# A change to a kernel

A Trainium2 kernel in Tile. Each change is traced through the code before it is run; then its result is given, and at the end why.

## The inputs

From the reference program:

~~~python
D_MODEL = 1024
BATCH = 1
SEQ = 512
DEPTH = 1
CHUNK = 64
EPS = 1e-6
LRU_WIDTH = D_MODEL
LRU_HEADS = 8
LRU_HEAD_DIM = LRU_WIDTH // LRU_HEADS
LRU_CONV = 4
LRU_C = 8.0
CONV_WIDTH = D_MODEL
CONV_GROUPS = 8
CONV_K = 3
N_BRANCHES = 2
IN_COLS = 2 * LRU_WIDTH + 3 * CONV_WIDTH + N_BRANCHES * D_MODEL
PEER_HEADS = 8
PEER_NKEYS = 128
PEER_N = PEER_NKEYS * PEER_NKEYS
PEER_DKEY = 256
PEER_HALF = PEER_DKEY // 2
PEER_TOPK = 16
PEER_BLOCK = 128
kernel_name = "hybrid_rglru_shortconv_peer"
_drawn_inputs = setup_inputs
def setup_inputs(seed: int = 0) -> dict:
    key = jax.random.key(seed)
    ks = jax.random.split(key, 20)
    f = jnp.float32
    L = DEPTH
    def nrm(k, shape, scale):
        return jax.random.normal(k, shape, f) * scale
    x = nrm(ks[0], (BATCH, SEQ, D_MODEL), 1.0)
    norm1_g = 1.0 + nrm(ks[1], (L, D_MODEL), 0.02)
    w_in = nrm(ks[2], (L, D_MODEL, IN_COLS), D_MODEL ** -0.5)
    conv_a_w = nrm(ks[3], (L, LRU_CONV, LRU_WIDTH), LRU_CONV ** -0.5)
    conv_a_b = nrm(ks[4], (L, LRU_WIDTH), 0.01)
    w_a = nrm(ks[5], (L, LRU_HEADS, LRU_HEAD_DIM, LRU_HEAD_DIM), LRU_HEAD_DIM ** -0.5)
    b_a = nrm(ks[6], (L, LRU_WIDTH), 0.01)
    w_x = nrm(ks[7], (L, LRU_HEADS, LRU_HEAD_DIM, LRU_HEAD_DIM), LRU_HEAD_DIM ** -0.5)
    b_x = nrm(ks[8], (L, LRU_WIDTH), 0.01)
    a_init = jax.random.uniform(ks[9], (L, LRU_WIDTH), f, 0.9, 0.999)
    sig = a_init ** (1.0 / LRU_C)
    lru_lambda = jnp.log(sig) - jnp.log1p(-sig)
    conv_b_w = nrm(ks[10], (L, CONV_K, CONV_WIDTH), CONV_K ** -0.5)
    w_out = nrm(ks[11], (L, D_MODEL, D_MODEL), D_MODEL ** -0.5)
    norm2_g = 1.0 + nrm(ks[12], (L, D_MODEL), 0.02)
    peer_wq = nrm(ks[13], (L, D_MODEL, PEER_HEADS * PEER_DKEY), D_MODEL ** -0.5)
    peer_subkeys = nrm(ks[14], (L, PEER_HEADS, 2, PEER_NKEYS, PEER_HALF), PEER_HALF ** -0.5)
    peer_u = nrm(ks[15], (L, PEER_N, D_MODEL), D_MODEL ** -0.5)
    peer_v = nrm(ks[16], (L, PEER_N, D_MODEL), PEER_HEADS ** -0.5)
    final_g = 1.0 + nrm(ks[17], (D_MODEL,), 0.02)
    return {"x": x, "norm1_g": norm1_g, "w_in": w_in, "conv_a_w": conv_a_w, "conv_a_b": conv_a_b,
            "w_a": w_a, "b_a": b_a, "w_x": w_x, "b_x": b_x, "lru_lambda": lru_lambda,
            "conv_b_w": conv_b_w, "w_out": w_out, "norm2_g": norm2_g, "peer_wq": peer_wq,
            "peer_subkeys": peer_subkeys, "peer_u": peer_u, "peer_v": peer_v, "final_g": final_g}
def setup_inputs(seed=0):
    import zlib
    import numpy as np
    out = dict(_drawn_inputs(seed))
    spreads = {}
    factors = {'b_a': 51.297, 'b_x': 38.198, 'final_g': 8.238}
    for name, (base, spread) in spreads.items():
        noise = np.random.default_rng([zlib.crc32(name.encode()), seed]).standard_normal(out[name].shape)
        drawn = base * np.exp(spread * noise) if base else spread * noise
        out[name] = __import__('jax').numpy.asarray(drawn.astype(out[name].dtype))
    for name, factor in factors.items():
        out[name] = (out[name] * factor).astype(out[name].dtype)
    return out
~~~

## The kernel

This version passes the check below.

~~~python
from contextlib import ExitStack, contextmanager
import concourse.bass as bass
import concourse.tile as tile
from concourse import mybir
from concourse.masks import make_identity
from concourse._compat import with_exitstack
F32 = mybir.dt.float32
F32R = mybir.dt.float32r
F16 = mybir.dt.float16
I32 = mybir.dt.int32
U32 = mybir.dt.uint32
AF = mybir.ActivationFunctionType
ALU = mybir.AluOpType
AX = mybir.AxisListType
P = 128
S = 512
D = 1024
KD = D // P
NTT = S // P
HEADS = 8
TOPK = 16
NKEY = 128
NDT = NTT - 1
TD = NDT * P
EPS = 1e-6
LRU_C = 8.0
GSC = 16384.0
NEG = -3.0e38
CROWS = [16 // (a + 1) for a in range(16)]
NC = sum(CROWS)
CGROUPS = [(0, 1, 16), (1, 1, 8), (2, 1, 5), (3, 1, 4), (4, 1, 3), (5, 3, 2), (8, 8, 1)]
OC = 8
AHEAD = 6
SPILL = 54
OB = 2
HST = (0, 0, 0, 0) + (1,) * 13 + (1, 1, 1, 1, 1, 1)
HB = (6, 6, 8)
HPRE = 2
HPRO = 2
HPRO2 = 1
GSTEP = (1, 0)
OPOOL = ()
SB = 3
RB = 7
GTAIL = 0.5
LATE = 2
GLEFT = 3
GR = 3
TWO = ("xa", "xc", "cv", "hh", "yb", "gga", "sma")
@with_exitstack
def tile_block(ctx: ExitStack, tc: tile.TileContext, x, w_in, vecs, w_ax, w_out, n2row, w_q, skT,
               uT, u_tab, v_tab, frow, out, dbg=None):
    nc = tc.nc
    sync, act, dve, pool, pe = nc.sync, nc.scalar, nc.vector, nc.gpsimd, nc.tensor
    const = ctx.enter_context(tc.tile_pool(name="const", bufs=1))
    strm = ctx.enter_context(tc.tile_pool(name="strm", bufs=1))
    ps = ctx.enter_context(tc.tile_pool(name="ps", bufs=1, space=bass.MemoryType.PSUM))
    dram = ctx.enter_context(tc.tile_pool(name="dram", bufs=1, space=bass.MemoryType.DRAM))
    def ps_a(name):
        return ps.tile([P, 512], F32, tag="a", name=name, bufs=2)
    def ps_b(name):
        return ps.tile([P, 512], F32, tag="b", name=name, bufs=6)
    ident = const.tile([P, P], F32, name="ident")
    make_identity(nc, ident)
    vec = const.tile([P, 13, KD], F32, name="vec")
    one = const.tile([P, 1], F32, name="one")
    dve.memset(one, 1.0)
    act.activation(one, one, AF.Sqrt)
    x2d = dram.tile([NTT, P, D], F32, name="x2d")
    def dump(name, ap):
        if dbg is not None and name in dbg:
            sync.dma_start(dbg[name], ap)
    def load(src, name, nsub=None):
        raw = strm.tile([P, D], F32, tag="raw", name=f"raw_{name}", bufs=RB)
        dst = raw if nsub is None else raw.rearrange("p (a b) -> p a b", a=nsub)
        sync.dma_start(dst, src)
        return raw
    def split(raw, name, lo_eng):
        hi = strm.tile([P, D], F32R, tag="hi", name=f"hi_{name}", bufs=SB)
        lo = strm.tile([P, D], F32R, tag="lo", name=f"lo_{name}", bufs=SB)
        act.activation(hi, raw, AF.Copy)
        lo_eng.tensor_tensor(lo, raw, hi, op=ALU.subtract)
        return hi, lo
    def load_split(src, name, lo_eng, nsub=None):
        return split(load(src, name, nsub), name, lo_eng)
    def sumsq(src, dst, pl, name):
        junk = pl.tile([P, D], F32, tag="junk", name=f"nj_{name}", bufs=1)
        act.activation(junk[:, :src.shape[1]], src, AF.Square, accum_out=dst)
    def rstd_of(ss, pl, name):
        n = ss.shape[1]
        ms, y, w = [pl.tile([P, n], F32, tag=f"nst{n}{m}", name=f"nst{m}_{name}", bufs=2) for m in range(3)]
        dve.tensor_scalar(ms, ss, 1.0 / D, EPS, op0=ALU.mult, op1=ALU.add)
        act.activation(y, ms, AF.Sqrt)
        dve.reciprocal(y, y)
        dve.tensor_tensor(w, y, y, op=ALU.mult)
        dve.tensor_tensor(w, w, ms, op=ALU.mult)
        dve.tensor_scalar(w, w, -0.5, 1.5, op0=ALU.mult, op1=ALU.add)
        dve.tensor_tensor(y, y, w, op=ALU.mult)
        return y
    def norm_scale(pl, rs, name):
        xns = []
        xa_ = pl.tile([P, NTT, D], F32, tag="mh", name=name, bufs=1)
        for t in range(NTT):
            xn = xa_[:, t, :]
            if t % 2 == 0:
                dve.tensor_scalar(xn, xs[t], rs[:, t:t + 1], None, op0=ALU.mult)
            else:
                act.activation(xn, xs[t], AF.Copy, scale=rs[:, t:t + 1])
            xns.append(xn)
        return xns
    def transpose_split(srcs, g_row, hi, lo, name):
        n = len(srcs) * P
        pts = [(ps_a if k < 2 else ps_b)(f"pt_{name}_{k}") for k in range(KD)]
        for t, s_ in enumerate(srcs):
            for k in range(KD):
                pe.transpose(pts[k][:, t * P:(t + 1) * P], s_[:, k * P:(k + 1) * P], ident)
        for k in range(KD):
            g = vec[:, g_row, k:k + 1]
            act.activation(hi[:, k, :], pts[k][:, :n], AF.Copy, scale=g)
            dve.scalar_tensor_tensor(lo[:, k, :], pts[k][:, :n], g, hi[:, k, :], op0=ALU.mult, op1=ALU.subtract)
    def mm3(pt, wh, wl, xh, xl, ks, start=True, stop=True):
        n = len(ks)
        for m, k in enumerate(ks):
            pe.matmul(pt, wh(k), xh(k), start=start and m == 0, stop=False)
            pe.matmul(pt, wh(k), xl(k), start=False, stop=False)
            pe.matmul(pt, wl(k), xh(k), start=False, stop=stop and m == n - 1)
    a1h = const.tile([P, KD, S], F32R, name="a1h")
    a1l = const.tile([P, KD, S], F32R, name="a1l")
    with ExitStack() as fctx:
        fp = fctx.enter_context(tc.tile_pool(name="fp", bufs=1))
        xs = []
        for t in range(NTT):
            xt = fp.tile([P, D], F32, name=f"x{t}")
            sync.dma_start(xt, x[t * P:(t + 1) * P, :])
            xs.append(xt)
        sync.dma_start(vec, vecs)
        ss1 = fp.tile([P, NTT], F32, name="ss1")
        for t in range(NTT):
            sumsq(xs[t], ss1[:, t:t + 1], fp, f"n1_{t}")
        transpose_split(norm_scale(fp, rstd_of(ss1, fp, "n1"), "xn"), 11, a1h, a1l, "n1")
        ml = fp.tile([P, KD, S], F32R, name="ml")
        sp = fp.tile([P, KD], F32, name="sp")
        lam = vec[:, 7, :]
        ab = fp.tile([P, KD], F32, name="sp_ab")
        y = fp.tile([P, KD], F32, name="sp_y")
        z = fp.tile([P, KD], F32, name="sp_z")
        z2 = fp.tile([P, KD], F32, name="sp_z2")
        q = fp.tile([P, KD], F32, name="sp_q")
        act.activation(ab, lam, AF.Abs)
        act.activation(y, ab, AF.Exp, scale=-1.0)
        dve.tensor_scalar(z, y, 2.0, None, op0=ALU.add)
        dve.reciprocal(z, z)
        dve.tensor_tensor(z, z, y, op=ALU.mult)
        dve.tensor_tensor(z2, z, z, op=ALU.mult)
        dve.tensor_scalar(q, z2, 1.0 / 19, 1.0 / 17, op0=ALU.mult, op1=ALU.add)
        for m in (15, 13, 11, 9, 7, 5, 3, 1):
            dve.tensor_tensor(q, q, z2, op=ALU.mult)
            dve.tensor_scalar(q, q, 1.0 / m, None, op0=ALU.add)
        dve.tensor_tensor(q, q, z, op=ALU.mult)
        dve.tensor_scalar(ab, lam, -1.0, 0.0, op0=ALU.mult, op1=ALU.max)
        dve.scalar_tensor_tensor(sp, q, 2.0, ab, op0=ALU.mult, op1=ALU.add)
        dve.tensor_scalar(sp, sp, LRU_C / 2.0, None, op0=ALU.mult)
        mh = fp.tile([P, KD, S], F32R, tag="mh", name="mh", bufs=1)
        def tmp(name, shape=None, dt=F32):
            tag = name.split("_")[0]
            return fp.tile(shape or [P, S], dt, tag=tag, name=name, bufs=2 if tag in TWO else 1)
        def section(s, c):
            hi, lo = load_split(w_in[s * KD + c], f"in{s}_{c}", dve)
            pt = ps_a(f"pin{s}_{c}") if s % 2 else ps_b(f"pin{s}_{c}")
            mm3(pt, lambda k: hi[:, k * P:(k + 1) * P], lambda k: lo[:, k * P:(k + 1) * P],
                lambda k: a1h[:, k, :], lambda k: a1l[:, k, :], range(KD))
            return pt
        def v(row, c):
            return vec[:, row, c:c + 1]
        for c in range(KD):
            pxa = section(0, c)
            xa = tmp(f"xa_{c}", [P, S + 3])
            dve.memset(xa[:, 0:3], 0.0)
            act.activation(xa[:, 3:], pxa, AF.Copy)
            xc = tmp(f"xc_{c}")
            dve.tensor_scalar(xc, xa[:, 0:S], v(0, c), v(4, c), op0=ALU.mult, op1=ALU.add)
            for j in range(1, 4):
                dve.scalar_tensor_tensor(xc, xa[:, j:j + S], v(j, c), xc, op0=ALU.mult, op1=ALU.add)
            xch = tmp(f"xch_{c}", dt=F32R)
            xcl = tmp(f"xcl_{c}", dt=F32R)
            act.activation(xch, xc, AF.Copy)
            dve.tensor_tensor(xcl, xc, xch, op=ALU.subtract)
            wax = tmp(f"wax_{c}", [P, 2, P])
            sync.dma_start(wax, w_ax[c])
            waxh = tmp(f"waxh_{c}", [P, 2, P], F32R)
            waxl = tmp(f"waxl_{c}", [P, 2, P], F32R)
            act.activation(waxh, wax, AF.Copy)
            dve.tensor_tensor(waxl, wax, waxh, op=ALU.subtract)
            pga = section(1, c)
            gga = tmp(f"gga_{c}")
            act.activation(gga, pga, AF.Gelu_apprx_tanh)
            pcb = section(4, c)
            cbs = tmp(f"cbs_{c}")
            act.activation(cbs, pcb, AF.Copy)
            pgt = []
            for g in range(2):
                pt = ps_b(f"pgt{g}_{c}")
                mm3(pt, lambda k: waxh[:, g, :], lambda k: waxl[:, g, :],
                    lambda k: xch, lambda k: xcl, [0])
                pgt.append(pt)
            rg = tmp(f"rg_{c}")
            ig = tmp(f"ig_{c}")
            act.activation(rg, pgt[0], AF.Sigmoid, bias=v(5, c))
            act.activation(ig, pgt[1], AF.Sigmoid, bias=v(6, c))
            th = tmp(f"th_{c}")
            act.activation(th, rg, AF.Tanh, scale=sp[:, c:c + 1])
            sq = tmp(f"sq_{c}")
            act.activation(sq, th, AF.Sqrt)
            rc = tmp(f"rc_{c}")
            dve.tensor_scalar(rc, th, 1.0, None, op0=ALU.add)
            dve.reciprocal(rc, rc)
            aa = tmp(f"aa_{c}")
            dve.tensor_scalar(aa, th, -1.0, 1.0, op0=ALU.mult, op1=ALU.add)
            dve.tensor_tensor(aa, aa, rc, op=ALU.mult)
            dve.scalar_tensor_tensor(sq, sq, 2.0, rc, op0=ALU.mult, op1=ALU.mult)
            dve.tensor_tensor(ig, ig, xc, op=ALU.mult)
            dve.tensor_tensor(sq, sq, ig, op=ALU.mult)
            hh = tmp(f"hh_{c}")
            dve.tensor_tensor_scan(hh, aa, sq, initial=0.0, op0=ALU.mult, op1=ALU.add)
            dve.tensor_tensor(hh, hh, gga, op=ALU.mult)
            pvb = section(2, c)
            cv = tmp(f"cv_{c}", [P, S + 2])
            dve.memset(cv[:, 0:2], 0.0)
            dve.tensor_tensor(cv[:, 2:], pvb, cbs, op=ALU.mult)
            yb = tmp(f"yb_{c}")
            dve.tensor_scalar(yb, cv[:, 0:S], v(8, c), None, op0=ALU.mult)
            for j in range(1, 3):
                dve.scalar_tensor_tensor(yb, cv[:, j:j + S], v(8 + j, c), yb, op0=ALU.mult, op1=ALU.add)
            pbb = section(3, c)
            dve.tensor_tensor(yb, pbb, yb, op=ALU.mult)
            pma = section(5, c)
            sma = tmp(f"sma_{c}")
            act.activation(sma, pma, AF.Sigmoid)
            pmb = section(6, c)
            smb = tmp(f"smb_{c}")
            act.activation(smb, pmb, AF.Sigmoid)
            dve.tensor_tensor(hh, hh, sma, op=ALU.mult)
            dve.tensor_tensor(yb, yb, smb, op=ALU.mult)
            dve.tensor_tensor(hh, hh, yb, op=ALU.add)
            act.activation(mh[:, c, :], hh, AF.Copy)
            dve.tensor_tensor(ml[:, c, :], hh, mh[:, c, :], op=ALU.subtract)
        ss2 = fp.tile([P, 2, NTT], F32, name="ss2")
        for h in range(2):
            pts = [ps_b(f"po{h}_{t}") for t in range(NTT)]
            for kp in range(4):
                src = w_out[kp * 256:(kp + 1) * 256, h * 512:(h + 1) * 512].rearrange("(a p) d -> p a d", p=P)
                hi, lo = load_split(src, f"out{h}_{kp}", dve, nsub=2)
                for t in range(NTT):
                    mm3(pts[t], lambda k: mh[:, k, t * P:(t + 1) * P], lambda k: ml[:, k, t * P:(t + 1) * P],
                        lambda k: hi[:, (k % 2) * 512:(k % 2 + 1) * 512], lambda k: lo[:, (k % 2) * 512:(k % 2 + 1) * 512],
                        [2 * kp, 2 * kp + 1], start=kp == 0, stop=kp == 3)
            for t in range(NTT):
                sl = slice(h * 512, (h + 1) * 512)
                dve.tensor_tensor(xs[t][:, sl], pts[t], xs[t][:, sl], op=ALU.add)
                sumsq(xs[t][:, sl], ss2[:, h, t:t + 1], fp, f"n2_{h}_{t}")
            if h == 0:
                act.activation(one, ss2[:, 0, 0:1], AF.Sqrt)
        t0 = const.tile([P, D], F32, name="t0")
        n2b = fp.tile([P, D], F32, tag="junk", name="n2b", bufs=1)
        sync.dma_start(n2b, n2row.partition_broadcast(P))
        dve.tensor_tensor(ss2[:, 0], ss2[:, 0], ss2[:, 1], op=ALU.add)
        xns = norm_scale(fp, rstd_of(ss2[:, 0], fp, "n2"), "x2n")
        transpose_split(xns, 12, a1h, a1l, "n2")
        dve.tensor_tensor(t0, xns[0], n2b, op=ALU.mult)
        for t in range(NTT):
            act.dma_start(x2d[t], xs[t])
            dump(f"x2_{t}", xs[t])
    gp = ctx.enter_context(tc.tile_pool(name="gp", bufs=1))
    eall = gp.tile([P, NTT, P], F32, name="eall")
    gall = gp.tile([P, NTT, P], F32, name="gall")
    ei0 = gp.tile([P, P], I32, name="ei0")
    w0 = gp.tile([P, P], F32, name="w0")
    d0 = gp.tile([P, P], F32, name="d0")
    ha = ctx.enter_context(tc.tile_pool(name="ha", bufs=1))
    gidx = {}
    rpool = [(gp, GR)]
    def gather(tab, n, name):
        ix = gidx.get(name, ei0[:, n:n + 1])
        rp, nb = rpool[-1]
        rows = rp.tile([P, D], F32, tag="rows", name=name, bufs=nb)
        ins = pool.indirect_dma_start(out=rows, out_offset=None, in_=tab,
                                in_offset=bass.IndirectOffsetOnAxis(ap=ix, axis=0))
        tc.keep_in_program_order(ins)
        return rows
    dq = []
    def gather_u(n):
        rows = gather(u_tab, n, f"ru{n}")
        dq.append(lambda: dve.scalar_tensor_tensor(rows, rows, 1.0, t0, op0=ALU.mult, op1=ALU.mult,
                                                   accum_out=d0[:, n:n + 1]))
    def drain(left):
        while len(dq) > left:
            dq.pop(0)()
    def gather_w(h):
        hs = slice(h * TOPK, (h + 1) * TOPK)
        act.activation(w0[:, hs], d0[:, hs], AF.Gelu_apprx_tanh)
        dve.tensor_tensor(w0[:, hs], w0[:, hs], gall[:, 0, hs], op=ALU.mult)
    def gather_v(n):
        rows = gather(v_tab, n, f"rv{n}")
        dq.append(lambda: dve.scalar_tensor_tensor(acc0, rows, w0[:, n:n + 1], acc0, op0=ALU.mult, op1=ALU.add))
    hg = {}
    hn = 0
    @contextmanager
    def pinned():
        bb = nc.cur_bb.bb
        n0 = len(bb.instructions)
        yield
        last = {}
        for ins in bb.instructions[n0:]:
            e = ins.engine
            if e in last and e != mybir.EngineType.SP:
                tc.add_manual_dep(ins, last[e].name, mybir.DependencyInfo(
                    mybir.DependencyClass.NoSync, mybir.DependencyReason.DATA), reason="order")
            last[e] = ins
    def h_tile(i, lo_eng):
        hi, lo = load_split(uT[i], f"u{i}", lo_eng)
        h_act(i, h_mm(i, hi, lo))
    def h_mm(i, hi, lo):
        pt = ps_a(f"ph{i}")
        mm3(pt[:, :TD], lambda k: hi[:, k * P:(k + 1) * P], lambda k: lo[:, k * P:(k + 1) * P],
            lambda k: a1h[:, k, P:], lambda k: a1l[:, k, P:], range(KD))
        return pt
    def h_act(i, pt):
        g = ha.tile([P, TD], F32, tag="hg", name=f"hg{i}", bufs=AHEAD)
        act.activation(g, pt[:, :TD], AF.Gelu_apprx_tanh)
        if i >= NKEY - SPILL:
            act.dma_start(hd[i - (NKEY - SPILL)], g)
        else:
            hg[i] = g
    def h_get(i):
        if i not in hg:
            hg[i] = ha.tile([P, TD], F32, tag="hg", name=f"hr{i}", bufs=AHEAD)
            sync.dma_start(hg[i], hd[i - (NKEY - SPILL)])
        return hg[i]
    hd = dram.tile([max(SPILL, 1), P, TD], F32, name="hd")
    hord = list(range(NKEY - SPILL, NKEY)) + list(range(NKEY - SPILL))
    nlag = SPILL + AHEAD
    gd = dram.tile([P, P, TD], F32, name="gd")
    pend = []
    def flush():
        while pend:
            h_act(*pend.pop(0))
    def h_load():
        nonlocal hn
        if hn < nlag:
            raws.append((hord[hn], load(uT[hord[hn]], f"u{hord[hn]}")))
            hn += 1
    def h_split():
        if raws:
            i, raw = raws.pop(0)
            nxt.append((i, split(raw, f"u{i}", pool)))
    def h_run():
        if nxt:
            i, (hi, lo) = nxt.pop(0)
            pend.append((i, h_mm(i, hi, lo)))
    raws, nxt = [], []
    def h_turn(n):
        for _ in range(n):
            if len(raws) < 2:
                h_load()
            h_run()
            h_split()
            flush()
    order = pinned()
    order.__enter__()
    with ExitStack() as qctx:
        qp = qctx.enter_context(tc.tile_pool(name="qp", bufs=1))
        ic = qp.tile([P, NC, TOPK], F16, name="ic")
        pool.iota(ic, pattern=[[1, NC], [0, TOPK]], base=0, channel_multiplier=0, allow_small_or_imprecise_dtypes=True)
        def top16(items, w, nm):
            mrs = []
            for vals, idx, src in items:
                dve.max(vals[:, 0:8], src)
            for vals, idx, src in items:
                dve.max_index(idx[:, 0:8], vals[:, 0:8], src)
            for n, (vals, idx, src) in enumerate(items):
                mr = qp.tile([P, P], F32, tag="mr", name=f"mr_{nm}_{n}", bufs=NTT)
                dve.match_replace(out=mr[:, :w], in_to_replace=vals[:, 0:8], in_values=src, imm_value=NEG)
                mrs.append(mr)
            for mr, (vals, idx, src) in zip(mrs, items):
                dve.max(vals[:, 8:16], mr[:, :w])
            for mr, (vals, idx, src) in zip(mrs, items):
                dve.max_index(idx[:, 8:16], vals[:, 8:16], mr[:, :w])
        def cand(dst, a, b, eng):
            c0 = 0
            for (r0, nr, w) in CGROUPS:
                o = dst[:, :, c0:c0 + nr * w].rearrange("p t (r w) -> p t r w", r=nr)
                i0 = a[:, :, r0:r0 + nr].unsqueeze(3).to_broadcast([P, NTT, nr, w])
                i1 = b[:, :, 0:w].unsqueeze(2).to_broadcast([P, NTT, nr, w])
                eng.tensor_tensor(o, i0, i1, op=ALU.add)
                c0 += nr * w
        skh = qp.tile([P, 2 * HEADS, NKEY], F32R, name="skh")
        skl = qp.tile([P, 2 * HEADS, NKEY], F32R, name="skl")
        NM = 2 * HEADS
        qraw, qsp, pqs, qhl, pcs = {}, {}, {}, {}, {}
        hv = {}
        def q_load(m):
            if m < NM:
                qraw[m] = load(w_q[m], f"q{m}")
        def q_split(m):
            if m < NM:
                hi = qp.tile([P, D], F32R, tag="qhi", name=f"qhi{m}", bufs=3)
                lo = qp.tile([P, D], F32R, tag="qlo", name=f"qlo{m}", bufs=3)
                act.activation(hi, qraw[m], AF.Copy)
                pool.tensor_tensor(lo, qraw[m], hi, op=ALU.subtract)
                qsp[m] = (hi, lo)
        def q_mm(m):
            hi, lo = qsp.pop(m)
            pqs[m] = ps_a(f"pq{m}")
            mm3(pqs[m], lambda k: hi[:, k * P:(k + 1) * P], lambda k: lo[:, k * P:(k + 1) * P],
                lambda k: a1h[:, k, :], lambda k: a1l[:, k, :], range(KD))
        def q_hl(m):
            qh = qp.tile([P, S], F32R, tag="qh", name=f"qh{m}", bufs=2)
            ql = qp.tile([P, S], F32R, tag="ql", name=f"ql{m}", bufs=2)
            act.activation(qh, pqs[m], AF.Copy)
            dve.tensor_tensor(ql, pqs[m], qh, op=ALU.subtract)
            qhl[m] = (qh, ql)
        def sc_mm(m):
            qh, ql = qhl.pop(m)
            psc = ps_b(f"psc{m}")
            mm3(psc, lambda k: skh[:, m, :], lambda k: skl[:, m, :], lambda k: qh, lambda k: ql, [0])
            scs = qp.tile([P, S], F32, tag="scs", name=f"scs{m}", bufs=2)
            act.activation(scs, psc, AF.Copy)
            pcs[m] = scs
        def sc_tr(m):
            scs = pcs[m]
            pcs[m] = ps_b(f"pc{m}")
            for t in range(NTT):
                pe.transpose(pcs[m][:, t * P:(t + 1) * P], scs[:, t * P:(t + 1) * P], ident)
        def sc_top(m):
            h, p2 = divmod(m, 2)
            if p2 == 0:
                hv[h] = dict(
                    st=qp.tile([P, 2, NTT, TOPK], F32, tag="st", name=f"st{h}", bufs=2),
                    si=qp.tile([P, 2, NTT, TOPK], U32, tag="si", name=f"si{h}", bufs=2))
            pc = pcs.pop(m)
            top16([(hv[h]["st"][:, p2, t, :], hv[h]["si"][:, p2, t, :], pc[:, t * P:(t + 1) * P])
                   for t in range(NTT)], P, f"s{m}")
        def head_cand(h):
            v_ = hv[h]
            st, si = v_["st"], v_["si"]
            sf = qp.tile([P, 2, NTT, TOPK], F32, tag="sf", name=f"sf{h}", bufs=2)
            dve.tensor_copy(sf, si)
            dve.tensor_scalar(sf[:, 0], sf[:, 0], float(NKEY), None, op0=ALU.mult)
            cv = qp.tile([P, NTT, NC], F32, tag="cv", name=f"cv{h}", bufs=2)
            ce = v_["ce"] = qp.tile([P, NTT, NC], F32, tag="ce", name=f"ce{h}", bufs=3)
            cand(cv, st[:, 0], st[:, 1], dve)
            cand(ce, sf[:, 0], sf[:, 1], pool)
            be = v_["be"] = qp.tile([P, NTT, TOPK], F32, tag="be", name=f"be{h}", bufs=3)
            po = qp.tile([P, NTT, TOPK], U32, tag="po", name=f"po{h}", bufs=2)
            pf = v_["pf"] = qp.tile([P, NTT, TOPK], F16, tag="pf", name=f"pf{h}", bufs=2)
            top16([(be[:, t, :], po[:, t, :], cv[:, t, :]) for t in range(NTT)], NC, f"c{h}")
            dve.tensor_copy(pf, po)
            ex = v_["ex"] = qp.tile([P, NTT, TOPK], F32, tag="ex", name=f"ex{h}", bufs=2)
            dve.tensor_tensor(ex, be, be[:, :, 0:1].to_broadcast([P, NTT, TOPK]), op=ALU.subtract)
        def head_eq(h):
            v_ = hv[h]
            v_["ev"] = []
            for t in range(NTT):
                eq = qp.tile([P, NC, TOPK], F16, tag="eq", name=f"eq{h}_{t}", bufs=3)
                ev = qp.tile([P, NC, TOPK], F32, tag="ev", name=f"ev{h}_{t}", bufs=7)
                dve.tensor_tensor(eq, ic, v_["pf"][:, t, :].unsqueeze(1).to_broadcast([P, NC, TOPK]), op=ALU.is_equal)
                v_["ev"].append((eq, ev))
            act.activation(v_["ex"], v_["ex"], AF.Exp)
        def head_mul(h, ts):
            for t in ts:
                eq, ev = hv[h]["ev"][t]
                pool.tensor_tensor(ev, eq, hv[h]["ce"][:, t, :].unsqueeze(2).to_broadcast([P, NC, TOPK]), op=ALU.mult)
        def head_sum(h):
            v_ = hv.pop(h)
            hs = slice(h * TOPK, (h + 1) * TOPK)
            ex = v_["ex"]
            sm = qp.tile([P, NTT], F32, tag="sm", name=f"sm{h}", bufs=2)
            dve.tensor_reduce(sm, ex, op=ALU.add, axis=AX.X)
            dve.reciprocal(sm, sm)
            dve.tensor_tensor(gall[:, :, hs], ex, sm.unsqueeze(2).to_broadcast([P, NTT, TOPK]), op=ALU.mult)
            for t in range(NTT):
                dve.tensor_reduce(eall[:, t, hs], v_["ev"][t][1].rearrange("p c k -> p k c"), op=ALU.add, axis=AX.X)
            dve.tensor_copy(ei0[:, hs], eall[:, 0, hs])
        q_load(0)
        q_load(1)
        q_split(0)
        for m in range(2):
            raw = load(skT[:, m * HEADS:(m + 1) * HEADS, :], f"sk{m}", nsub=HEADS)
            rv = raw.rearrange("p (a b) -> p a b", a=HEADS)
            msl = slice(m * HEADS, (m + 1) * HEADS)
            act.activation(skh[:, msl, :], rv, AF.Copy)
            dve.tensor_tensor(skl[:, msl, :], rv, skh[:, msl, :], op=ALU.subtract)
        q_load(2)
        q_split(1)
        for s_ in range(NM + 7):
            q_load(s_ + 3)
            q_split(s_ + 2)
            if s_ == 1:
                for _ in range(HPRE):
                    h_load()
                    h_split()
            if s_ < NM:
                q_mm(s_)
            if 0 <= s_ - 1 < NM:
                sc_mm(s_ - 1)
            if 0 <= s_ - 2 < NM:
                sc_top(s_ - 2)
            h, odd = divmod(s_ - 3, 2)
            if odd == 0:
                if 0 <= h < HEADS:
                    head_cand(h)
                if 0 <= h - 1 < HEADS:
                    head_mul(h - 1, (2, 3))
            else:
                if 0 <= h < HEADS:
                    head_eq(h)
                    head_mul(h, (0, 1))
                if 0 <= h - 1 < HEADS:
                    head_sum(h - 1)
            if s_ < NM:
                q_hl(s_)
            h_turn(HST[s_])
            if 0 <= s_ - 1 < NM:
                sc_tr(s_ - 1)
    dump("eall", eall)
    dump("gall", gall)
    gsched = []
    for h in range(HEADS):
        for n in range(h * TOPK, (h + 1) * TOPK):
            gsched.append((gather_u, n))
        if h > 0:
            gsched.append((gather_w, h - 1))
            for n in range((h - 1) * TOPK, h * TOPK):
                gsched.append((gather_v, n))
    gsched.append((gather_w, HEADS - 1))
    for n in range((HEADS - 1) * TOPK, HEADS * TOPK):
        gsched.append((gather_v, n))
    gpos = [0]
    def gather_release(n, i):
        names, p = [], gpos[0]
        while len(names) < n and p < len(gsched):
            f, a = gsched[p]
            if f is not gather_w:
                names.append(("ru" if f is gather_u else "rv") + str(a))
            p += 1
        if names:
            t = dp.tile([P, 4], I32, tag="eix", name=f"eix{i}", bufs=4)
            for m, nm in enumerate(names):
                c = int(nm[2:])
                tc.keep_in_program_order(act.activation(t[:, m:m + 1], eall[:, 0, c:c + 1], AF.Copy))
                gidx[nm] = t[:, m:m + 1]
    def gather_steps(n, left=0):
        while n > 0 and gpos[0] < len(gsched):
            f, a = gsched[gpos[0]]
            f(a)
            drain(left)
            gpos[0] += 1
            if f is not gather_w:
                n -= 1
    with ExitStack() as gctx:
        op = gctx.enter_context(tc.tile_pool(name="op", bufs=1))
        io = op.tile([P, P, OC], F16, name="io")
        pool.iota(io, pattern=[[1, P], [0, OC]], base=0, channel_multiplier=0, allow_small_or_imprecise_dtypes=True)
        if True:
            h_turn(HPRO)
            pte = ps_b("pte")
            ptg = ps_b("ptg")
            for t in range(NDT):
                pe.transpose(pte[:, t * P:(t + 1) * P], eall[:, 1 + t, :], ident)
                pe.transpose(ptg[:, t * P:(t + 1) * P], gall[:, 1 + t, :], ident)
            ei = op.tile([P, TD], I32, name="ei")
            e2 = op.tile([P, TD], I32, name="e2")
            i16 = op.tile([P, TD], F16, name="i16")
            j16 = op.tile([P, TD], F16, name="j16")
            gs = op.tile([P, TD], F32, name="gs")
            g1 = op.tile([P, TD], F16, name="g1")
            g2 = op.tile([P, TD], F16, name="g2")
            dve.tensor_copy(ei, pte[:, :TD])
            dve.tensor_scalar(e2, ei, 7, None, op0=ALU.arith_shift_right)
            dve.tensor_copy(i16, e2)
            dve.tensor_scalar(e2, ei, NKEY - 1, None, op0=ALU.bitwise_and)
            dve.tensor_copy(j16, e2)
            dve.tensor_scalar(gs, ptg[:, :TD], GSC, None, op0=ALU.mult)
            dve.tensor_copy(g1, gs)
            dve.tensor_tensor(g2, gs, g1, op=ALU.subtract)
            h_turn(HPRO2)
            for t_ in range(NDT):
                stg = op.tile([P, P, P], F32, tag="stg", name=f"stg{t_}", bufs=1)
                for s_ in range(P // OC):
                    sub = t_ * (P // OC) + s_
                    ts = slice(sub * OC, (sub + 1) * OC)
                    def bc(tl):
                        return tl[:, ts].unsqueeze(1).to_broadcast([P, P, OC])
                    oj, oi, o1, o2 = [op.tile([P, P, OC], F16, tag=n, name=f"{n}_{sub}", bufs=OB)
                                      for n in ("oj", "oi", "o1", "o2")]
                    dve.tensor_tensor(oi, io, bc(i16), op=ALU.is_equal)
                    dve.tensor_tensor(oj, io, bc(j16), op=ALU.is_equal)
                    (pool if sub % 4 in OPOOL else dve).tensor_tensor(o1, oi, bc(g1), op=ALU.mult)
                    dve.tensor_tensor(o2, oi, bc(g2), op=ALU.mult)
                    for q4 in range(OC // 4):
                        pg = ps_b(f"pg{sub}_{q4}")
                        for t in range(4):
                            o = pg[:, t * P:(t + 1) * P]
                            pe.matmul(o, oj[:, :, q4 * 4 + t], o1[:, :, q4 * 4 + t], start=True, stop=False)
                            pe.matmul(o, oj[:, :, q4 * 4 + t], o2[:, :, q4 * 4 + t], start=False, stop=True)
                        tt = s_ * OC + q4 * 4
                        act.activation(stg[:, :, tt:tt + 4], pg.rearrange("p (t i) -> p i t", t=4), AF.Copy)
                    if s_ % 2 == 0:
                        for _ in range(2 if s_ >= 8 else 1):
                            if len(raws) < RB:
                                h_load()
                        flush()
                        h_split()
                    if s_ % 2 == 1:
                        h_run()
                        gather_steps(GSTEP[(sub // 2) % len(GSTEP)], 2)
                for q4 in range(4):
                    sl = slice(q4 * 32, (q4 + 1) * 32)
                    sync.dma_start(gd[sl, :, t_ * P:(t_ + 1) * P].rearrange("i j t -> j i t"), stg[:, sl, :])
                for m in range(HB[t_]):
                    if len(raws) < RB:
                        h_load()
                    flush()
                    h_split()
                    h_run()
            while nxt or raws:
                flush()
                h_split()
                h_run()
            drain(0)
            flush()
    order.__exit__(None, None, None)
    dp = ctx.enter_context(tc.tile_pool(name="dp", bufs=1))
    rpool.append((dp, 6))
    acc0 = dp.tile([P, D], F32, name="acc0")
    dve.memset(acc0, 0.0)
    accs = [[ps_b(f"acc{t}_{h}") for h in range(2)] for t in range(NDT)]
    gdone = sum(1 for f, _ in gsched[:gpos[0]] if f is not gather_w)
    ng = 2 * P - gdone
    wts = [2 if i < NKEY - nlag else GTAIL if i < NKEY - 4 else 0 for i in range(NKEY)]
    pace, done = [], 0
    for i in range(NKEY):
        want = -(-ng * sum(wts[:i + 1]) // sum(wts))
        pace.append(int(want) - done)
        done = int(want)
    fgb = dp.tile([P, D], F32, name="fgb")
    x2s = [dp.tile([P, D], F32, name=f"x2s{t}") for t in range(NTT)]
    ssf = dp.tile([P, NTT, 2], F32, name="ssf")
    ssg = dp.tile([P, NTT], F32, name="ssg")
    def finish(t):
        x2 = x2s[t]
        for h in range(2):
            hsl = slice(h * 512, (h + 1) * 512)
            if t == 0:
                dve.tensor_tensor(x2[:, hsl], x2[:, hsl], acc0[:, hsl], op=ALU.add)
            else:
                dve.scalar_tensor_tensor(x2[:, hsl], accs[t - 1][h], 1.0 / GSC, x2[:, hsl],
                                         op0=ALU.mult, op1=ALU.add)
            sumsq(x2[:, hsl], ssf[:, t, h:h + 1], dp, f"nf_{t}_{h}")
        dve.tensor_tensor(ssg[:, t:t + 1], ssf[:, t, 0:1], ssf[:, t, 1:2], op=ALU.add)
        r = rstd_of(ssg[:, t:t + 1], dp, f"nf_{t}")
        for h in range(2):
            hsl = slice(h * 512, (h + 1) * 512)
            dve.scalar_tensor_tensor(x2[:, hsl], x2[:, hsl], r, fgb[:, hsl], op0=ALU.mult, op1=ALU.mult)
            sync.dma_start(out[t * P:(t + 1) * P, hsl], x2[:, hsl])
    def v_mm(i, t, hi, lo, wh, wl):
        ts = slice(t * P, (t + 1) * P)
        first, last = i == 0, i == NKEY - 1
        for h in range(2):
            hsl = slice(h * 512, (h + 1) * 512)
            pe.matmul(accs[t][h], wh[:, ts], hi[:, hsl], start=first, stop=False)
            pe.matmul(accs[t][h], wh[:, ts], lo[:, hsl], start=False, stop=False)
        for h in range(2):
            hsl = slice(h * 512, (h + 1) * 512)
            pe.matmul(accs[t][h], wl[:, ts], hi[:, hsl], start=False, stop=last)
    late = []
    for i in range(NKEY):
        hi, lo = load_split(v_tab[i * P:(i + 1) * P, :], f"v{i}", dve)
        gt = dp.tile([P, TD], F32, tag="gt", name=f"gt{i}", bufs=4)
        sync.dma_start(gt, gd[i])
        wf = dp.tile([P, TD], F32, tag="wf", name=f"wf{i}", bufs=2)
        wh = dp.tile([P, TD], F32R, tag="wh", name=f"wh{i}", bufs=3)
        wl = dp.tile([P, TD], F32R, tag="wl", name=f"wl{i}", bufs=3)
        dve.tensor_tensor(wf, gt, h_get(i), op=ALU.mult)
        act.activation(wh, wf, AF.Copy)
        dve.tensor_tensor(wl, wf, wh, op=ALU.subtract)
        if i < NKEY - LATE:
            for t in range(NDT):
                v_mm(i, t, hi, lo, wh, wl)
        else:
            late.append((hi, lo, wh, wl))
        if hn < NKEY:
            h_tile(hord[hn], dve)
            hn += 1
        gather_release(pace[i], i)
        gather_steps(pace[i], GLEFT)
        if i == 32:
            sync.dma_start(fgb, frow.partition_broadcast(P))
        if i in (36, 40, 44, 48):
            t = (i - 36) // 4
            sync.dma_start(x2s[t], x2d[t])
        if i == NKEY - LATE - 1:
            drain(0)
            finish(0)
    for t in range(NDT):
        for m, a in enumerate(late):
            v_mm(NKEY - LATE + m, t, *a)
        finish(t + 1)
def _layout(inp):
    import numpy as np
    a = {k: np.asarray(v) for k, v in inp.items()}
    c = np.ascontiguousarray
    vecs = np.concatenate([a["conv_a_w"][0], a["conv_a_b"], a["b_a"], a["b_x"], a["lru_lambda"],
                           a["conv_b_w"][0], a["norm1_g"], a["norm2_g"]], axis=0)
    return {
        "x": c(a["x"][0]),
        "w_in": c(a["w_in"][0].reshape(KD, P, 56, P).transpose(2, 1, 0, 3)).reshape(56, P, D),
        "vecs": c(vecs.reshape(13, KD, P).transpose(2, 0, 1)),
        "w_ax": c(np.stack([a["w_a"][0], a["w_x"][0]], axis=2)),
        "w_out": c(a["w_out"][0]),
        "n2row": c(a["norm2_g"]),
        "w_q": c(a["peer_wq"][0].reshape(KD, P, 16, P).transpose(2, 1, 0, 3)).reshape(16, P, D),
        "skT": c(a["peer_subkeys"][0].reshape(16, NKEY, P).transpose(2, 0, 1)),
        "uT": c(a["peer_u"][0].reshape(NKEY, P, KD, P).transpose(0, 3, 2, 1)).reshape(NKEY, P, D),
        "u_tab": c(a["peer_u"][0]),
        "v_tab": c(a["peer_v"][0]),
        "frow": c(a["final_g"].reshape(1, D)),
    }
_INS = ["x", "w_in", "vecs", "w_ax", "w_out", "n2row", "w_q", "skT", "uT", "u_tab", "v_tab", "frow"]
def kernel(**inputs):
    import concourse.bacc as _bacc
    import concourse.tile as _tile
    from concourse import mybir as _mybir
    from concourse.bass_utils import run_bass_kernel_spmd as _run
    nc = _bacc.Bacc("TRN2", target_bir_lowering=False, num_devices=1)
    lay = _layout(inputs)
    arrays, args = {}, []
    for name in _INS:
        arrays[f"in_{name}_dram"] = lay[name]
        args.append(nc.dram_tensor(f"in_{name}_dram", lay[name].shape, _mybir.dt.from_np(lay[name].dtype),
                                   kind="ExternalInput").ap())
    args.append(nc.dram_tensor("out_0_dram", (S, D), F32, kind="ExternalOutput").ap())
    with _tile.TileContext(nc) as tc:
        tile_block(tc, *args)
    r = _run(nc, [arrays], core_ids=[0])
    return r.results[0]["out_0_dram"].reshape(1, S, D)
~~~

## The check

Each version is built for the chip and then run in the instruction-level simulator with its race detector on. The run must end, and the outputs must be finite and agree with the reference within bounds. A version can fail by a data race, a semaphore race, a deadlock, NaN or inf, wrong values, a read of memory that it has not written, or a refusal by the build. The simulator fills memory that was never written with NaN and refuses most reads of bytes that still belong to an earlier tile. Tile gives a tile its slot at its first write; tiles of one tag take their slots in the order in which the code first writes them, while other ready work may be reordered; a deadlock over slots is found when the kernel is built.

## Change 1, to the kernel above

~~~diff
--- before.py
+++ after.py
@@ -33,10 +33,10 @@
 AHEAD = 6
 SPILL = 54
 OB = 2
-HST = (0, 0, 0, 0) + (1,) * 13 + (1, 1, 1, 1, 1, 1)
+HST = (0,0,0)+(1,)*13+(1,1,1,1)
 HB = (6, 6, 8)
 HPRE = 2
-HPRO = 2
+HPRO = 1
 HPRO2 = 1
 GSTEP = (1, 0)
 OPOOL = ()
@@ -455,8 +455,8 @@
             pf = v_["pf"] = qp.tile([P, NTT, TOPK], F16, tag="pf", name=f"pf{h}", bufs=2)
             top16([(be[:, t, :], po[:, t, :], cv[:, t, :]) for t in range(NTT)], NC, f"c{h}")
             dve.tensor_copy(pf, po)
-            ex = v_["ex"] = qp.tile([P, NTT, TOPK], F32, tag="ex", name=f"ex{h}", bufs=2)
-            dve.tensor_tensor(ex, be, be[:, :, 0:1].to_broadcast([P, NTT, TOPK]), op=ALU.subtract)
+            dve.tensor_tensor(gall[:, :, h * TOPK:(h + 1) * TOPK], be, be[:, :, 0:1].to_broadcast([P, NTT, TOPK]),
+                              op=ALU.subtract)
         def head_eq(h):
             v_ = hv[h]
             v_["ev"] = []
@@ -465,20 +465,21 @@
                 ev = qp.tile([P, NC, TOPK], F32, tag="ev", name=f"ev{h}_{t}", bufs=7)
                 dve.tensor_tensor(eq, ic, v_["pf"][:, t, :].unsqueeze(1).to_broadcast([P, NC, TOPK]), op=ALU.is_equal)
                 v_["ev"].append((eq, ev))
-            act.activation(v_["ex"], v_["ex"], AF.Exp)
-        def head_mul(h, ts):
+        def head_mul(h, ts, eng=None):
             for t in ts:
                 eq, ev = hv[h]["ev"][t]
-                pool.tensor_tensor(ev, eq, hv[h]["ce"][:, t, :].unsqueeze(2).to_broadcast([P, NC, TOPK]), op=ALU.mult)
+                (eng or pool).tensor_tensor(ev, eq, hv[h]["ce"][:, t, :].unsqueeze(2).to_broadcast([P, NC, TOPK]), op=ALU.mult)
+        def gates():
+            gv = gall.rearrange("p t (h k) -> p (t h) k", h=HEADS)
+            sm = qp.tile([P, NTT * HEADS], F32, name="sm")
+            act.activation(gall, gall, AF.Exp)
+            dve.tensor_reduce(sm, gv, op=ALU.add, axis=AX.X)
+            dve.reciprocal(sm, sm)
+            dve.tensor_tensor(gv, gv, sm.unsqueeze(2).to_broadcast([P, NTT * HEADS, TOPK]), op=ALU.mult)
         def head_sum(h):
             v_ = hv.pop(h)
             hs = slice(h * TOPK, (h + 1) * TOPK)
-            ex = v_["ex"]
-            sm = qp.tile([P, NTT], F32, tag="sm", name=f"sm{h}", bufs=2)
-            dve.tensor_reduce(sm, ex, op=ALU.add, axis=AX.X)
-            dve.reciprocal(sm, sm)
-            dve.tensor_tensor(gall[:, :, hs], ex, sm.unsqueeze(2).to_broadcast([P, NTT, TOPK]), op=ALU.mult)
-            for t in range(NTT):
+            for t in (1, 2, 3, 0):
                 dve.tensor_reduce(eall[:, t, hs], v_["ev"][t][1].rearrange("p c k -> p k c"), op=ALU.add, axis=AX.X)
             dve.tensor_copy(ei0[:, hs], eall[:, 0, hs])
         q_load(0)
@@ -492,7 +493,7 @@
             dve.tensor_tensor(skl[:, msl, :], rv, skh[:, msl, :], op=ALU.subtract)
         q_load(2)
         q_split(1)
-        for s_ in range(NM + 7):
+        for s_ in range(NM + 4):
             q_load(s_ + 3)
             q_split(s_ + 2)
             if s_ == 1:
@@ -509,14 +510,23 @@
             if odd == 0:
                 if 0 <= h < HEADS:
                     head_cand(h)
-                if 0 <= h - 1 < HEADS:
+                if 0 <= h - 1 < HEADS - 1:
                     head_mul(h - 1, (2, 3))
+                if h == HEADS:
+                    gates()
+                    head_sum(h - 1)
             else:
-                if 0 <= h < HEADS:
+                if h == HEADS - 1:
+                    head_sum(h - 1)
                     head_eq(h)
-                    head_mul(h, (0, 1))
-                if 0 <= h - 1 < HEADS:
-                    head_sum(h - 1)
+                    head_mul(h, (1, 0))
+                    head_mul(h, (2, 3), dve)
+                else:
+                    if 0 <= h < HEADS:
+                        head_eq(h)
+                        head_mul(h, (0, 1))
+                    if 0 <= h - 1 < HEADS - 1:
+                        head_sum(h - 1)
             if s_ < NM:
                 q_hl(s_)
             h_turn(HST[s_])
~~~

### Trace

1. Hunks in order.
 - `HST` is now 3 zeros, 13 ones, 4 ones (20 entries). `HPRO` goes 2→1. Both set how many `h_turn` trips run.
 - `head_cand`: tile `ex` is gone. `be - be[:, :, 0:1]` now goes into `gall[:, :, h*16:(h+1)*16]`.
 - `head_eq` loses its Exp. `head_mul` gains `eng`. New `gates()` uses tile `sm` [128, 32], Exp on all of `gall`, a reduce, a reciprocal and a multiply.
 - `head_sum` loses its softmax part, and its reduce order becomes t = 1, 2, 3, 0.
 - Loop length goes from `NM + 7` = 23 to `NM + 4` = 20.
 - The branch body: head 7 gets its own order, with `head_mul(7, (2, 3), dve)`. Step 19 runs `gates()` and `head_sum(7)`.

2. Indexing. `HST[s_]` is read for s_ = 0..19, and the tuple has 20 entries. Every other per-step call is guarded. The last `sc_mm` (m=15) is at s_=16, `sc_tr(15)` at the end of s_=16, and `sc_top(15)` at s_=17. Nothing was left for 20..22 except what the diff moved.

3. Does each head get every stage once?
 - s_=0 gives divmod(-3,2) = (-2,1): h=-2, no branch fires. s_=1 gives (-1,0), s_=2 gives (-1,1): nothing.
 - s_=3: cand(0). s_=4: eq(0), mul(0,(0,1)). s_=5: cand(1), mul(0,(2,3)). s_=6: eq(1), mul(1,(0,1)), sum(0).
 - s_=16: h=6, eq(6), mul(6,(0,1)), sum(5). s_=17: cand(7), then `0 <= 6 < 7`, so mul(6,(2,3)).
 - s_=18: h=7, sum(6), eq(7), mul(7,(1,0)) on pool, mul(7,(2,3)) on dve.
 - s_=19: h=8, odd 0. `0 <= 7 < 7` is false, so no second mul(7). `h == HEADS` runs gates and sum(7).
 
 Each stage appears once per head, and `hv[7]` from `head_cand(7)` exists when `head_sum(6)` pops key 6.

4. Leftover readers of `ex`? The old ones were the Exp in `head_eq` and four lines in `head_sum`; all are deleted. No `v_["ex"]` remains.

5. Is all of `gall` written before the Exp? Head h writes columns 16h..16h+15 for t = 0..3; heads 0..7 cover 128 columns in all four rows. The last write is in `head_cand(7)` at s_=17, and `gates()` is emitted at s_=19. The dependency from DVE write to ACT read goes through the tracked tile, so the semaphore is generated. No byte of NaN fill is read.

6. Is `gall` read before normalisation? Readers are `ptg` transposes of `gall[:, 1 + t, :]` and `gather_w` with `gall[:, 0, hs]`, both emitted after the loop. A read of raw differences would need an earlier emission, and none is printed.

7. Arithmetic of `gates`. `gall` is [128, 4, 128] with steps 128 and 1. Splitting the last axis gives h step 16, k step 1; t step 128 = 8·16, so `(t h)` is one axis of 32 with step 16. `gv` is a view on the same bytes, [128, 32, 16]. The reduce over X gives [128, 32], matching `sm`. The broadcast is [128, 32, 16]. Group (t,h) gets exactly its own 16 exponentials summed, as the old code did per head. The differences are at most 0 because `be[..., 0]` is the largest, so Exp lies in (0, 1], and the sum is at least 1. No inf, no division by zero. Everything is F32, so no low-precision accumulation arises. `sm` has a single tile, with no other `sm` tile left in `qp`.

8. Legality of the DVE multiply: `eq` is F16, `ce` is F32 broadcast, output `ev` F32, all SBUF, all starting at partition 0. The Trainium skill's VectorE page says the engine computes in fp32 and converts operands; its hang rule needs two SBUF inputs starting in different quadrants, and here both start in quadrant 0. The mixed F16/F32 pair occurs already in `g2 = gs - g1` on dve.

9. Slots of `eq` (bufs 3) for head 7. DVE order is pinned: eq7_0, eq7_1, eq7_2, eq7_3. The fourth needs a release among the first three. Could DVE block on itself, since mul(7,2) is now on DVE behind eq7_3? Under oldest-first reuse eq7_3 needs eq7_0's reader, pool mul(7,0). Pool runs mul(7,1), then mul(7,0); each needs eq7_1 or eq7_0 (written already), ce7 and an `ev` slot, none of which waits for eq7_3. Reuse of eq7_1's slot would clear even earlier. Before that, the head 6 `eq` tiles were read by mul(6,(2,3)) at s_=17 and earlier. The two pool muls close it: had they stood on DVE behind eq7_3 too, a cycle would exist.

10. Slots of `ev` (bufs 7). First-write order by code: ev7_1, ev7_0, ev7_2, ev7_3 are numbers 28, 29, 30, 31. They follow three tiles of head 5 and one of head 6. Head 5 is released by `head_sum(5)` at s_=16. ev6_0 is released by `head_sum(6)`, whose last reduce is t=0, and that sits ahead of `head_eq(7)` on DVE. `head_sum(6)` needs pool mul(6,(2,3)) from s_=17, which waits on nothing from step 18. At s_=16 the peak is 4 (head 5) + 2 (head 6) = 6. No cycle.

11. Other `qp` tags: `pf` (2), `be` (3), `ce` (3). pf7 replaces pf5, read at s_=14. ce7 replaces ce4, read by s_=13. Space: `ex` removed 2×256 bytes, and `sm` is 128 bytes, so the pool shrinks.

12. Does the shorter h schedule still load enough tiles? `h_get(i)` for i < 74 must find `hg[i]`, else it indexes `hd` negatively.
 - HPRE: hn=2. `HST` gives 17 loads: 19. HPRO: 20. HPRO2: 21.
 - t_=0: 4·1 + 4·2 = 12, hn=33, raws=4. HB 6: 39.
 - t_=1: 4, then 2, 2, 1, 1 because of the cap RB=7: 49. HB 6: 55.
 - t_=2: s_=0,2,4,6 give 59, s_=8 gives 60 = `nlag`.
 
 The drain loop then empties raws and nxt, so hg 0..5 exist when the main loop starts, and h_tile(6+i) follows as before.

13. Does the earlier turn at s_=3 break slots? After HPRE, `nxt` holds 2. A turn loads, runs one, splits one: three `hi`/`lo` slots at most, SB=3. `ph` takes `ps_a` after `q_hl(3)` is emitted, so its two slots recycle on earlier readers. `a1h` is written long before. In `raw`, one unsplit q tile plus one u tile fits 7.

14. `head_sum` order (1,2,3,0): all four `eall` rows are written, and `ei0` copies row 0 after it. At s_=19 sum(7) reads ev7_1 and ev7_0 from pool and ev7_2 and ev7_3 from DVE; the same-engine reads are tracked accesses of tiles, so the ordering is generated. Correct values follow.

15. Weighing. No stage is lost, no slot cycle appears, all new bytes have a writer, and operands are legal. The riskiest new access is the whole-tile Exp and `gv` view of `gall`; the `head_cand` write to all eight column ranges by s_=17, with readers only after the loop, closes it. A residual risk is how the builder merges `(t h)` in one rearrange, though its steps are compatible. The forecast is a pass.

Verdict before the run: it passes the check (chance of passing: 91 in 100).

### Result

The version passed the check.

## Why change 1 passed

A near version deadlocked:

~~~text
DeadlockException: Deadlock detected!
Tile ev7_3_5059 (needed by I-5065, InstTensorTensor from kernel.py::472) is waiting for a slot of tag 'ev' of pool 'qp' (bufs=7); all of that tag's slots are held by ev6_0_4878, ev6_1_4881, ev6_2_4884, ev6_3_4887, ev7_0_5050, ev7_1_5053, ev7_2_5056.
Tile raw_u99_5677 (needed by I-5678, InstDMACopy from kernel.py::76) is waiting for a slot of tag 'raw' of pool 'strm' (bufs=7); all of that tag's slots are held by raw_u92_5158, raw_u93_5192, raw_u94_5249, raw_u95_5312, raw_u96_5403, raw_u97_5493, raw_u98_5587.
If the tiles on a line above must be live at the same time, raise bufs= for their tag or give some of them another tag.
[cut]
~~~

From that version to this one (the hunks that bear on the fault; 3 others are left out):

~~~diff
--- before.py
+++ after.py
@@ -513,15 +514,18 @@
                     head_mul(h - 1, (2, 3))
                 if h == HEADS:
+                    gates()
                     head_sum(h - 1)
             else:
                 if h == HEADS - 1:
+                    head_sum(h - 1)
                     head_eq(h)
                     head_mul(h, (1, 0))
                     head_mul(h, (2, 3), dve)
-                elif 0 <= h < HEADS:
-                    head_eq(h)
-                    head_mul(h, (0, 1))
-                if 0 <= h - 1 < HEADS - 1:
-                    head_sum(h - 1)
+                else:
+                    if 0 <= h < HEADS:
+                        head_eq(h)
+                        head_mul(h, (0, 1))
+                    if 0 <= h - 1 < HEADS - 1:
+                        head_sum(h - 1)
             if s_ < NM:
                 q_hl(s_)
~~~

The tightest place is the `ev` tag. `bufs=7` cannot hold heads 6 and 7 together, since each needs four tiles and 4 + 4 = 8. `head_mul(h, (2, 3), dve)` puts the writes of ev7_2 and ev7_3 on DVE, and the DVE reduces of `head_sum(6)` are what free the ev6 tiles. `pinned()` keeps the instructions of each engine except SP in code order, so DVE cannot run a later reduce to free a slot for an earlier multiply.

In the near version `head_sum(h - 1)` came after the DVE multiplies. Its message names that state: ev7_3 waits, and all seven slots are held by ev6_0 to ev6_3 and ev7_0 to ev7_2. The releases stood behind the waiting `InstTensorTensor`. The raw_u99 line is likely downstream of this stall.

Here `head_sum(h - 1)` precedes `head_eq(h)` in the `h == HEADS - 1` branch. Head 6 is reduced first, and its inputs come from Pool multiplies emitted by step 17, so four slots come free before the multiplies of head 7 need them. In the starting kernel every multiply ran on Pool, so a Pool wait left DVE free to reduce. The rule comes from the code (`bufs=7`, `pinned()`), with the message confirming the full tag.

On a chip. No chip run of this version is shown, and a pass in the simulator leaves that open.

The trace in hindsight. Step 10 decided it: `head_sum(6)` stands ahead of `head_eq(7)` on DVE, so a slot of head 6 is free for ev7_3. Three side claims are false.

Step 2: "Nothing was left for 20..22 except what the diff moved". The old loop also ran `h_turn(1)` at each of those three steps, and those turns are dropped. Step 12's load count still reaches 60.

Step 3: "`hv[7]` from `head_cand(7)`". The entry is created by `sc_top(14)` at s_=16, and `head_cand(7)` only adds `ce`, `be` and `pf` to it. It still exists when `head_sum(6)` pops key 6.

Step 4: "four lines in `head_sum`". Three deleted lines there name `ex`: the lookup, the reduce and the multiply.

Step 9 assumes oldest-first slot reuse, a guess, though it also treats eq7_1's slot. Step 15 ranks the `gall` view as riskiest; the near run points to step 10's order instead. The pass settles step 15's doubt about merging `(t h)`.

To carry over. When a change moves a tile's writer onto the engine that also runs the releasing reads, under pinned order, count live tiles of that tag against `bufs` and check that the releases stand earlier on that engine.
